# A change to a kernel

A Trainium2 kernel in raw Bass. Each change is traced through the code before it is run; then its result is given, and at the end why.

## The inputs

From the reference program:

~~~python
D_MODEL = 1024
BATCH = 1
SEQ = 512
DEPTH = 1
CHUNK = 64
MIX_WIDTH = D_MODEL
HG_WIDTH = MIX_WIDTH // 2
CONV_WIDTH = MIX_WIDTH - HG_WIDTH
HG_EXPAND = 128
HG_HEADS = HG_WIDTH // HG_EXPAND
HG_DK = HG_EXPAND
HG_DV = HG_WIDTH // HG_HEADS
CONV_K = 3
N_MEM = 256
XA_HEADS = 4
XA_HEAD_DIM = D_MODEL // XA_HEADS
D_FF = ((8 * D_MODEL // 3 + 255) // 256) * 256
IN_COLS = 4 * HG_WIDTH + 3 * CONV_WIDTH
EPS = 1e-6
kernel_name = "hymba_hgrn2_shortconv_macaron_block"
_drawn_inputs = setup_inputs
def setup_inputs(seed: int = 0) -> dict:
    key = jax.random.key(seed)
    ks = iter(jax.random.split(key, 32))
    def nrm(shape, scale):
        return jax.random.normal(next(ks), shape, jnp.float32) * scale
    def gain(shape):
        return 1.0 + nrm(shape, 0.02)
    L = DEPTH
    return {
        "x": nrm((BATCH, SEQ, D_MODEL), 1.0),
        "mem": nrm((BATCH, N_MEM, D_MODEL), 1.0),
        "ffn1_norm": gain((L, D_MODEL)),
        "ffn1_w_gu": nrm((L, D_MODEL, 2 * D_FF), D_MODEL ** -0.5),
        "ffn1_w_down": nrm((L, D_FF, D_MODEL), D_FF ** -0.5),
        "mix_norm": gain((L, D_MODEL)),
        "w_in": nrm((L, D_MODEL, IN_COLS), D_MODEL ** -0.5),
        "lb_logits": nrm((DEPTH + 1, HG_WIDTH), 0.5),
        "hg_norm": gain((L, HG_DV)),
        "conv_w": nrm((L, CONV_K, CONV_WIDTH), CONV_K ** -0.5),
        "conv_norm": gain((L, CONV_WIDTH)),
        "w_out": nrm((L, MIX_WIDTH, D_MODEL), MIX_WIDTH ** -0.5),
        "xa_norm": gain((L, D_MODEL)),
        "mem_norm": gain((L, D_MODEL)),
        "xa_wq": nrm((L, D_MODEL, D_MODEL), D_MODEL ** -0.5),
        "xa_wkv": nrm((L, D_MODEL, 2 * D_MODEL), D_MODEL ** -0.5),
        "xa_wo": nrm((L, D_MODEL, D_MODEL), D_MODEL ** -0.5),
        "ffn2_norm": gain((L, D_MODEL)),
        "ffn2_w_gu": nrm((L, D_MODEL, 2 * D_FF), D_MODEL ** -0.5),
        "ffn2_w_down": nrm((L, D_FF, D_MODEL), D_FF ** -0.5),
        "final_norm": gain((D_MODEL,)),
    }
def setup_inputs(seed=0):
    import zlib
    import numpy as np
    out = dict(_drawn_inputs(seed))
    spreads = {}
    factors = {'ffn1_norm': 5.079,
     'lb_logits': 3.118,
     'hg_norm': 8.0,
     'conv_norm': 4.782,
     'xa_norm': 8.0,
     'mem_norm': 8.0,
     'ffn2_norm': 8.0,
     'final_norm': 2.952}
    for name, (base, spread) in spreads.items():
        noise = np.random.default_rng([zlib.crc32(name.encode()), seed]).standard_normal(out[name].shape)
        drawn = base * np.exp(spread * noise) if base else spread * noise
        out[name] = __import__('jax').numpy.asarray(drawn.astype(out[name].dtype))
    for name, factor in factors.items():
        out[name] = (out[name] * factor).astype(out[name].dtype)
    return out
~~~

## The kernel

This version passes the check below. Parts that the changes do not touch are left out, as marked.

~~~python
import concourse.bass as bass
from concourse import mybir
from contextlib import ExitStack
D = 1024
T = 512
KC = D // 128
FF = 2816
FC = FF // 128
HEADS = 4
CC = 4
M = 256
XH = 4
CHUNK = 128
NCH = T // CHUNK
# ... lines 15 to 17 left out
SLOTS = 4
UNIT = 1024
DOWN_SPLIT = [8, 8, 6]
LEVELS = [64, 32, 16, 8, 4, 2, 1]
NL = len(LEVELS) + 1
MASK_COLS = 64 * len(LEVELS) + 128
PAIR = 258
XW = T + 128
U_FFN1 = 0
N_UP = 2 * FC
N_DOWN = KC * len(DOWN_SPLIT)
U_DOWN1 = U_FFN1 + N_UP
# ... lines 30 to 37 stand in the diff
XA_ORDER = [("q", 0), ("q", 1), ("vx", 0), ("S", 0), ("vx", 1), ("q", 2), ("T", 0), ("q", 3), ("O", 0),
            ("q", 4), ("S", 1), ("q", 5), ("q", 6), ("T", 1), ("S", 2), ("q", 7), ("O", 1), ("T", 2), ("S", 3), ("O", 2)]
XA_OWN = XA_ORDER.index(("T", 2))
XU = {}
_u = U_KT + KC
for _s in XA_ORDER:
# ... lines 44 to 55 left out
Q = T // 2
# ... lines 57 to 59 left out
for _n, _w in (("ffn1", KC), ("mix", KC), ("xa", KC), ("ffn2", KC), ("final", KC), ("mem", KC),
               ("hgn", 1), ("convn", CC), ("convw", 3 * CC), ("lb", 2 * HEADS)):
    PARAMS[_n] = _at
    _at += _w
NPAR = _at
HEAD_START = [1, 7, 12, 17]
HEAD_STEPS = [("A", 0), ("L", 0), ("L", 1), ("L", 2), ("K", 0), ("Q", 0), ("S", 0), ("O", 0), ("N", 0)]
STEPS = [[(kind, h, a) for h in range(HEADS) for r, (kind, a) in enumerate(HEAD_STEPS)
# ... lines 68 to 73 stand in the diff
    u8 = mybir.dt.uint8
    ALU = mybir.AluOpType
    ACT = mybir.ActivationFunctionType
    AX = mybir.AxisListType
    MULT, ADD, SUB = ALU.mult, ALU.add, ALU.subtract
    ctx = ExitStack()
    with ctx:
        def sb(name, shape, dt=f32, where=ctx):
            return where.enter_context(nc.sbuf_tensor(name, shape, dt))
        def sem(name):
            return ctx.enter_context(nc.semaphore(name))
# ... lines 85 to 90 left out
        rstd = sb("rstd", [128, T])
        acc = sb("acc", [128, T])
        sq = sb("sq", [128, 2, T])
        gbuf = sb("gbuf", [128, 2, T])
        u_mem = ExitStack()
        ubuf = sb("ubuf", [128, 2, T], f32, u_mem)
        u_mem.close()
        ubr = sb("ubr", [128, 2, T], f32r)
        convV, convC = ubuf[:, 0, :], ubuf[:, 1, :]
        half_tanh = gbuf[:, 0, :]
        ones = sb("ones", [128, 128])
        ident = sb("ident", [128, 128])
        masks = sb("masks", [128, MASK_COLS], u8)
        levels = sb("levels", [128, len(LEVELS), 128], u8)
        triangles = sb("triangles", [128, 2, 128], u8)
        par = sb("par", [128, NPAR])
        lbs = sb("lbs", [128, 8, HEADS])
        few = sb("few", [128, 2])
        eps, one = few[:, 0:1], few[:, 1:2]
        cols = sb("cols", [128, TT])
        ffn_mem = ExitStack()
        zf = sb("zf", [128, TILES * T], f32, ffn_mem)
        ffn_mem.close()
        zr = sb("zr", [128, TILES * T], f32r, ffn_mem)
        ffn_mem.close()
        def tiles(z, first, n=1):
            return z[:, first * T:(first + n) * T]
        def by_k(ap):
# ... lines 119 to 131 left out
        cat_h = sb("cat_h", [128, KC, T], f32r)
        cat_l = sb("cat_l", [128, KC, T], f32r)
        mix_mem = ExitStack()
        qf = sb("qf", [128, 2, 2 * T], f32, mix_mem)
        gb = sb("gb", [128, 2, T], f32, mix_mem)
# ... lines 137 to 140 left out
        X = sb("X", [128, 3 * XW + 256], f32, mix_mem)
# ... lines 142 to 145 left out
        S = sb("S", [128, NCH - 1, 128], f32, mix_mem)
        osq = sb("osq", [128, T], f32, mix_mem)
        onrm = sb("onrm", [128, T], f32, mix_mem)[:, :]
        convU = sb("convU", [128, 2 + T], f32, mix_mem)
        convO = sb("convO", [128, CC, T], f32, mix_mem)
        mix_mem.close()
        def by_chunk(ap):
            return ap.rearrange("p (g c t) -> p g c t", g=2, c=2)
# ... lines 154 to 165 stand in the diff
        eb = both[:, :, 1:TT:2, :]
        kd_eb = both[:, :, 0:TT:3, :]
        eb_kd = both[:, :, 1:3, :]
        lf_in = in_pairs(lf)[:, :, 1:257].rearrange("p g (c t) -> p g c t", c=2)
        b_in = b[:, :].rearrange("p (g c w) -> p g c w", g=2, c=2)[:, :, :, 0:128]
        def half_of(a, s):
            at_, m = XW * x_slot(a) + 128 * s, LEVELS[a]
            return X[:, at_:at_ + T].rearrange("p (i n s m) -> p i n s m", i=NCH, s=2, m=m)[:, :, :, s, :]
        def level_of(a):
            m, first = LEVELS[a], X[:, XW * x_slot(a):XW * x_slot(a) + 1]
            return bass.AP(first.tensor, first.offset, [list(first.ap[0]), [128 + m, 2], [2 * m, T // (2 * m)], [1, m]])
        def keys_of(a, g):
            at_ = XW * x_slot(a) + 256 * g + 128
            return X[:, at_:at_ + 128]
        def queries_of(a, g):
            at_, m = XW * x_slot(a) + 256 * g, LEVELS[a]
            halves = X[:, at_:at_ + 2 * (256 + m)].rearrange("p (s w) -> p s w", s=2)[:, :, 0:128]
# ... lines 183 to 185 left out
        upper = gbuf[:, :, :].rearrange("p a t -> p (a t)")[:, 0:128 * len(LEVELS)]
        lower = ubr[:, :, :].rearrange("p a t -> p (a t)")[:, 0:128 * len(LEVELS)]
# ... lines 188 to 210 left out
        o_bank = ctx.enter_context(nc.psum_tensor("o_bank", [128, 512], f32))
# ... lines 212 to 242 left out
        unit_used = sem("unit_used")
        group_read = sem("group_read")
# ... lines 245 to 250 left out
        rms_ready = sem("rms_ready")
# ... lines 252 to 262 left out
        act_out = sem("act_out")
        silu_done = sem("silu_done")
        lf_ready = sem("lf_ready")
        diff_ready = sem("diff_ready")
        exp_ready = sem("exp_ready")
        score_in = sem("score_in")
# ... lines 269 to 275 left out
        o_read = sem("o_read")
        osq_ready = sem("osq_ready")
        cat_new = sem("cat_new")
        cat_hi = sem("cat_hi")
        cat_lo = sem("cat_lo")
# ... lines 281 to 321 left out
        def pcol(name, i):
            return par[:, PARAMS[name] + i:PARAMS[name] + i + 1]
        DIFFS = len(LEVELS) + 1
        EXPS = DIFFS + 1
        FN = {s_: i for i, s_ in enumerate([s_ for s_ in MIX_SLOTS if s_[0] in "qfg"])}
        SN = {s_: i for i, s_ in enumerate([s_ for s_ in MIX_SLOTS if s_[0] in "qg"])}
# ... lines 328 to 331 left out
        for kind, i in MIX_SLOTS:
# ... lines 333 to 340 left out
        G_V = SLOT_GROUP[MIX_SLOTS.index(("v", 0))]
# ... lines 342 to 354 left out
        for steps_ in STEPS:
            n_uses += [(kind, h) for kind, h, _ in steps_ if kind in ("Q", "S", "N")]
        n_uses += ["conv", "mem", "xa"]
        n_uses += [(kind, i) for kind, i in XA_ORDER + [("T", 3), ("O", 3)] if kind in ("T", "O")]
        n_uses += ["ffn2", "final"]
        N = {n: i for i, n in enumerate(n_uses)}
        roots = [n for n in n_uses if isinstance(n, str) or n[0] == "N"]
        R = {n: i for i, n in enumerate(roots)}
        def x_slot(a):
# ... lines 364 to 369 stand in the diff
            sp.dma_start(par[:, :], params).then_inc(par_loaded, 16)
            for k in range(KC):
                sp.dma_start(x[:, k, :], x_t[k, :, :]).then_inc(x_loaded[k], 16)
                if k + 1 >= 2 and k + 1 < KC:
                    sp.dma_start(raw[:, :, 128 * k + 128:128 * k + 256],
                                 w_all[0:SLOTS, :, 128 * k + 128:128 * k + 256].rearrange("u p n -> p u n"))\
                      .then_inc(piece_loaded[k + 1], 16)
            sp.dma_start(gbuf[:, :, :].rearrange("p a t -> p (a t)")[:, 0:MASK_COLS], consts_mask)\
              .then_inc(mask_loaded, 16)
            sp.dma_start(ident[:, :], ident_d).then_inc(ident_loaded, 16)
            def whole(first, last):
                with sp.Fori(first // SLOTS, last // SLOTS) as i:
                    for c in range(SLOTS):
                        sp.wait_ge(lo_ready, i * SLOTS + (c - SLOTS + 1))
                        sp.dma_start(raw[:, c, :], w_all[bass.ds(i * SLOTS + c, 1), :, :].rearrange("a p n -> p (a n)"))\
# ... lines 385 to 413 left out
        def _(pool):
            def lo(slot):
                for k in range(0, KC, 2):
                    two = slice(128 * k, 128 * k + 256)
                    ins = nc.gpsimd.tensor_tensor(wl[:, slot, two], raw[:, slot, two], wh[:, slot, two].bitcast(f32), SUB)
# ... lines 419 to 424 left out
            def add_up(u0, which, j):
# ... lines 426 to 428 left out
                pool.dma_start(raw[:, 2 * p + 1, :], w_all[u, :, :], accum_op=ADD).then_inc(up_added[p], 16)
# ... lines 430 to 438 left out
        def _(act):
            def hi(u):
                slot = u % SLOTS
                act.wait_ge(raw_loaded[slot], u // SLOTS * 16)
                act.wait_ge(unit_used, u + 1 - SLOTS)
                nc.scalar.activation(wh[:, slot, :], raw[:, slot, :], ACT.Copy).then_inc(hi_ready, 1)
# ... lines 445 to 447 left out
            def ahead_loop(first, i4, c):
                u = first + c + SLOTS
                slot = u % SLOTS
                act.wait_ge(raw_loaded[slot], i4 * (16 // SLOTS) + 16 * (u // SLOTS))
                act.wait_ge(unit_used, i4 + (u + 1 - SLOTS))
                nc.scalar.activation(wh[:, slot, :], raw[:, slot, :], ACT.Copy).then_inc(hi_ready, 1)
            def square(src, n):
                if n >= 2:
                    act.wait_ge(sq_added, n - 1)
                nc.scalar.activation(sq[:, n % 2, :], src, ACT.Square).then_inc(sq_ready, 1)
            def new_x(phase, m, qn, split=True, i=None):
# ... lines 459 to 461 left out
                if split:
                    name = ["ffn1", "mix", "xa", "ffn2"][phase]
                    if i is None:
                        dst, gcol = xh[:, m, :], pcol(name, m)
                    else:
                        dst = xh[:, bass.ds(i * 4 + m, 1), :].rearrange("p a t -> p (a t)")
                        gcol = par[:, bass.ds(i * 4 + (gain[name] + m), 1)]
                    nc.scalar.activation(dst, xs, ACT.Copy, scale=gcol).then_inc(x_hi, 1)
# ... lines 470 to 473 left out
            def link(ins):
                own[0] += 1
                ins.then_inc(act_step, 1)
                act.wait_ge(act_step, own[0])
            def inverse_root(name, dst, src, width):
                if name not in ("ffn1", "mixcol"):
                    act.preload_act_table_set("natural_log_exp_and_others")
                act.wait_ge(n_done, N[name] + 1)
                link(nc.scalar.activation(dst, src, ACT.Ln, bias=eps, scale=1.0 / width))
                nc.scalar.activation(dst, dst, ACT.Exp, scale=-0.5).then_inc(rms_ready, 1)
            def ffn(norm, which):
# ... lines 485 to 487 left out
                def silu(j):
                    act.wait_ge(group_read, g0 + 2 * j + 5)
                    nc.scalar.activation(gbuf[:, j % 2, :], gbuf[:, j % 2, :], ACT.Silu).then_inc(silu_ready, 1)
                def silu_new(j):
# ... lines 492 to 494 left out
                    nc.scalar.activation(gbuf[:, j % 2, :], bank[(g0 + 2 * j) % 4][:, :], ACT.Silu).then_inc(silu_ready, 1)
                def x_split(i):
# ... lines 497 to 501 left out
                    nc.scalar.activation(xh[:, 2 * i:2 * i + 2, :], xn[:, 2 * i:2 * i + 2, :], ACT.Copy).then_inc(xn_hi, 1)
                def t_split(o):
                    act.wait_ge(t_new, 4 * which + o + 1)
                    nc.scalar.activation(t_h[o], t_f[o], ACT.Copy).then_inc(t_hi, 1)
                def a22_split(p, at, used):
                    act.wait_ge(a22_loaded[p], at)
                    act.wait_ge(unit_used, used)
                    nc.scalar.activation(a22_h[p], a22[p], ACT.Copy).then_inc(a22_hi, 1)
                def g2_split(u, at, used):
                    slot = u % SLOTS
                    act.wait_ge(up_added[slot // 2], at)
                    act.wait_ge(unit_used, used)
                    nc.scalar.activation(wh[:, slot, :], raw[:, slot, :], ACT.Copy).then_inc(hi_ready, 1)
                def pair(j, i=None):
# ... lines 516 to 520 left out
                    nc.scalar.activation(sum_h, sums, ACT.Copy).then_inc(sums_hi, 1)
                    act.wait_ge(r1_done, n + 1)
                    nc.scalar.activation(p1[p], E_bank[p], ACT.Copy).then_inc(p1_kept, 1)
# ... lines 524 to 538 left out
                    nc.scalar.activation(p5, c_bank[p], ACT.Copy).then_inc(p5_kept, 1)
                    act.wait_ge(r6_done, n + 1)
                    nc.scalar.activation(v2, E_bank[p], ACT.Copy).then_inc(v2_kept, 1)
                    act.wait_ge(gate_made, n + 1)
                    nc.scalar.activation(gbuf[:, p, :], gbuf[:, p, :], ACT.Silu).then_inc(silu_ready, 1)
                def hid_split(n):
                    if n == NF // 2 - 1:
                        act.wait_ge(group_read, g0 + P_UNIT + 4)
                    nc.scalar.activation(tiles(zr, 2 * n, 2), tiles(zf, HID + 2 * n, 2), ACT.Copy).then_inc(hid_hi, 2)
                def hid_last(j):
                    act.wait_ge(group_read, g0 + 2 * j + 2 + 4)
                    nc.scalar.activation(hid(j)[0], ubuf[:, j % 2, :], ACT.Copy).then_inc(hid_hi, 1)
# ... lines 551 to 624 left out
                else:
                    for m in range(KC):
                        for c in range(nd):
                            ahead(ud + m * nd + c)
                        if m < KC - 1:
                            new_x(phase, m, qn, False)
                            nc.scalar.activation(x[:, m, :], x[:, m, :], ACT.Copy, scale=pcol("final", m))\
# ... lines 632 to 638 left out
            for k in range(KC):
                ks = slice(128 * k, 128 * k + 128)
                if k > 0:
                    act.wait_ge(piece_loaded[k], 16)
                    ins = nc.scalar.activation(wh[:, :, ks], raw[:, :, ks], ACT.Copy)
# ... lines 644 to 648 left out
                nc.scalar.activation(xh[:, k, :], x[:, k, :], ACT.Copy, scale=pcol("ffn1", k)).then_inc(x_hi, 1)
                if k > 0:
                    square(x[:, k - 1, :], Q_X0 + k - 1)
            square(x[:, KC - 1, :], Q_X0 + KC - 1)
            act.wait_ge(consts_ready, 3)
            act.wait_ge(lb_diff, 1)
# ... lines 655 to 670 stand in the diff
                if kind == "L" and (h, a) != (0, 0):
                    decays(h, a)
                if kind == "K":
                    act.wait_ge(diff_ready, DIFFS * (h + 1))
                    nc.scalar.activation(eb_kd, eb_kd, ACT.Exp).then_inc(exp_ready, 1)
                    nc.scalar.activation(kd_eb, b_in, ACT.Exp).then_inc(exp_ready, 1)
                if kind == "O":
                    act.wait_ge(o_done, h + 1)
# ... lines 679 to 693 stand in the diff
                        act.wait_ge(act_out, FN[kind, c] + 1)
                    else:
                        nc.scalar.activation(by_chunk(half_tanh), buf, ACT.Tanh).then_inc(act_out, 1)
# ... lines 697 to 703 stand in the diff
                    act.wait_ge(group_read, SLOT_GROUP[at] + 5)
                    square(convO[:, c, :], Q_CONV + c)
            inverse_root("conv", osq[:, :], n_bank[:, :], 128 * CC)
            for c in range(CC):
                act.wait_ge(cat_new, HEADS + c + 1)
                nc.scalar.activation(cat_h[:, HEADS + c, :], convO[:, c, :], ACT.Copy).then_inc(cat_hi, 1)
# ... lines 710 to 714 left out
            for m in range(KC):
                ahead(U_WOUT + m)
                if m == 1:
                    inverse_root("mem", rstd[:, 0:M], n_bank[:, 0:M], D)
                new_x(2, m, Q_X2)
                for k in range(2 * (m - 2), 2 * (m - 1)) if 2 <= m < 6 else ():
                    act.wait_ge(mem_norm, k + 1)
                    nc.scalar.activation(mh[:, k, :], memf[:, k, :], ACT.Copy).then_inc(mem_hi, 1)
            for g in range(KC):
                ahead(U_KT + g)
                if g == 3:
                    inverse_root("xa", rstd[:, :], n_bank[:, :], D)
                act.wait_ge(unit_used, U_KT + g + 1)
                nc.scalar.activation(kTh[:, g, :], bank[(G_KT + g) % 4][:, 0:M], ACT.Copy).then_inc(kv_hi, 1)
            for kind, i in XA_ORDER + [("T", 3), ("O", 3)]:
# ... lines 730 to 734 left out
                if kind == "vx":
# ... lines 736 to 738 left out
                    for t in range(2):
                        nc.scalar.activation(vxh[:, t, 512 * i:512 * i + 512], bank[(XG["vx", i] + t) % 4][:, :],
                                             ACT.Copy).then_inc(kv_hi, 1)
                if kind == "S":
                    act.wait_ge(xmax_ready, i + 1)
                    if i > 0:
                        act.wait_ge(n_done, N["T", i - 1] + 1)
# ... lines 746 to 749 left out
                if kind == "T":
                    act.wait_ge(n_done, N["T", i] + 1)
                    for t, bk in enumerate((o_bank, n_bank)):
                        nc.scalar.activation(pTh[:, t, :], bk[:, :], ACT.Copy).then_inc(pt_hi, 1)
                if kind == "O":
                    act.wait_ge(n_done, N["O", i] + 1)
                    for d, bk in enumerate((o_bank, n_bank)):
                        nc.scalar.activation(cat_h[:, 2 * i + d, :], bk[:, :], ACT.Copy).then_inc(cat_hi, 1)
# ... lines 758 to 763 left out
            for h, bk in enumerate((n_bank, o_bank)):
                act.wait_ge(x_half, h + 1)
                nc.scalar.activation(sq[:, 1, HALVES[h]], x[:, KC - 1, HALVES[h]], ACT.Square).then_inc(sq_half, 1)
                act.wait_ge(n_done, N["final"] + h + 1)
                link(nc.scalar.activation(rstd[:, HALVES[h]], bk[:, HALVES[h]], ACT.Ln, bias=eps, scale=1.0 / D))
                nc.scalar.activation(rstd[:, HALVES[h]], rstd[:, HALVES[h]], ACT.Exp, scale=-0.5).then_inc(rms_ready, 1)
        @block.vector
        def _(dve):
            steps = [0]
            def link(ins):
                steps[0] += 1
                ins.then_inc(dve_step, 1)
                dve.wait_ge(dve_step, steps[0])
                return ins
# ... lines 778 to 782 left out
            V_.memset(rstd[:, :], 0.0).then_inc(group_read, 4)
# ... lines 784 to 791 left out
            V_.tensor_tensor(lbs[:, 2, :], l1, lbs[:, 0, :], SUB).then_inc(lb_diff, 1)
# ... lines 793 to 805 left out
            def add_squares(n, off=0):
# ... lines 807 to 809 left out
                V_.tensor_tensor(acc[:, :], acc[:, :], sq[:, n % 2, :], ADD).then_inc(sq_added, 1)
            def norm_of(name):
                dve.wait_ge(rms_ready, R[name] + 1)
# ... lines 813 to 819 left out
            def update_x(m, g, u, scale, i=None, nd=1):
# ... lines 821 to 823 left out
                V_.scalar_tensor_tensor(out=xs, in0=bank[(g + m) % 4][:, :], scalar=scale, in1=xs,
                                        op0=MULT, op1=ADD).then_inc(group_read, 1)
# ... lines 826 to 849 left out
            def ffn(norm, which):
# ... lines 851 to 857 left out
                def up(j):
                    dve.wait_ge(unit_used, u0 + 2 * j + 2)
                    V_.scalar_tensor_tensor(out=ubuf[:, j % 2, :], in0=bank[(g0 + 2 * j + 1) % 4][:, :], scalar=-1.0,
                                            in1=rstd[:, :], op0=MULT, op1=MULT).then_inc(group_read, 1)
                def hid_old(j):
                    dve.wait_ge(group_read, g0 + 2 * j + 2 + 4)
                    dve.wait_ge(silu_ready, hb + j + 1)
                    V_.tensor_tensor(tiles(zf, HID + j), ubuf[:, j % 2, :], gbuf[:, j % 2, :], MULT).then_inc(hid_new, 1)
                def hid_direct(j, dst):
                    dve.wait_ge(unit_used, u0 + 2 * j + 2)
                    dve.wait_ge(silu_ready, hb + j + 1)
                    V_.scalar_tensor_tensor(out=dst, in0=bank[(g0 + 2 * j + 1) % 4][:, :], scalar=-1.0,
                                            in1=gbuf[:, j % 2, :], op0=MULT, op1=MULT).then_inc(group_read, 2)
# ... lines 871 to 873 left out
                def x_low(i):
                    dve.wait_ge(xn_hi, 4 * which + i + 1)
                    two = slice(2 * i, 2 * i + 2)
                    V_.tensor_tensor(xl[:, two, :], xn[:, two, :], xh[:, two, :].bitcast(f32), SUB).then_inc(xn_lo, 2)
                B11, B12, B21, B22 = xn[:, 0:4, 0:Q], xn[:, 0:4, Q:T], xn[:, 4:8, 0:Q], xn[:, 4:8, Q:T]
                def t_make(o):
                    if o == 0:
                        dve.wait_ge(xn_new, KC * which + KC)
                        ins = V_.tensor_tensor(t_f[0], B11, B12, SUB)
                    elif o == 1:
                        dve.wait_ge(t_new, 4 * which + 1)
                        ins = V_.scalar_tensor_tensor(out=t_f[1], in0=t_f[0], scalar=-1.0, in1=B22, op0=MULT, op1=SUB)
                    elif o == 2:
                        ins = V_.tensor_tensor(t_f[2], B22, B12, SUB)
                    else:
                        dve.wait_ge(t_new, 4 * which + 2)
                        ins = V_.scalar_tensor_tensor(out=t_f[3], in0=t_f[1], scalar=-1.0, in1=B21, op0=MULT, op1=SUB)
                    ins.then_inc(t_new, 1)
                def t_low(o):
                    dve.wait_ge(t_hi, 4 * which + o + 1)
                    V_.tensor_tensor(t_l[o], t_f[o], t_h[o].bitcast(f32), SUB).then_inc(t_lo, 1)
                def unit_low(u, off=None):
                    slot = u % SLOTS
                    dve.wait_ge(hi_ready, u + 1 if off is None else off + (u + 1))
                    V_.tensor_tensor(wl[:, slot, :], raw[:, slot, :], wh[:, slot, :].bitcast(f32), SUB).then_inc(lo_ready, 1)
                def sums_make(p, n, refill=True):
                    if refill:
                        dve.wait_ge(sums_lo, n)
                    V_.tensor_tensor(sums[:, 0:T], raw[:, 2 * p + 1, T:2 * T], raw[:, 2 * p, 0:T], ADD).then_inc(s2_made, 1)
                    dve.wait_ge(s2_made, n + 1)
                    V_.tensor_tensor(sums[:, T:2 * T], sums[:, 0:T], raw[:, 2 * p, T:2 * T], ADD).then_inc(sums_made, 1)
                def a22_low(p, n):
                    dve.wait_ge(a22_hi, n + 1)
                    V_.tensor_tensor(a22_l[p], a22[p], a22_h[p].bitcast(f32), SUB).then_inc(a22_lo, 1)
                def sums_low(n):
                    dve.wait_ge(sums_hi, n + 1)
                    V_.tensor_tensor(sum_l, sums, sum_h.bitcast(f32), SUB).then_inc(sums_lo, 1)
# ... lines 911 to 913 left out
                def c22(j, n, u):
# ... lines 915 to 917 left out
                    V_.tensor_tensor(ubuf[:, p, Q:T], E_bank[p], p5, ADD).then_inc(c22_read, 1)
# ... lines 919 to 923 left out
                def hid21(j, i, n):
                    p = j % 2
                    dve.wait_ge(r4_done, n + 1)
                    ins = V_.tensor_tensor(hid_part(j, i, 0), E_bank[p], gbuf[:, p, 0:Q], MULT)
# ... lines 928 to 931 left out
                def c11(j, n, u):
# ... lines 933 to 935 left out
                    ins = V_.tensor_tensor(gbuf[:, p, 0:Q], b_bank[p], p1[p], ADD)
                    if j == st - 1:
                        ins.then_inc(group_read, 2 * st - 2)
                def c12(j, n):
# ... lines 940 to 942 left out
                    V_.tensor_tensor(gbuf[:, p, Q:T], c_bank[p], v2, ADD).then_inc(gate_made, 1)
# ... lines 944 to 1040 left out
                def hid_low(n):
                    dve.wait_ge(hid_hi, hb + 2 * n + 2)
                    V_.tensor_tensor(tiles(zr, HID + 2 * n, 2), tiles(zf, HID + 2 * n, 2),
                                     tiles(zr, 2 * n, 2).bitcast(f32), SUB).then_inc(hid_lo, 2)
                def hid_last(j):
                    dve.wait_ge(hid_hi, hb + j + 1)
                    V_.tensor_tensor(hid(j)[1], ubuf[:, j % 2, :], hid(j)[0].bitcast(f32), SUB).then_inc(hid_lo, 1)
# ... lines 1048 to 1066 left out
            for k in range(KC):
# ... lines 1068 to 1074 left out
                ins = V_.tensor_tensor(wl[:, :, ks], raw[:, :, ks], wh[:, :, ks].bitcast(f32), SUB)
# ... lines 1076 to 1080 left out
                V_.scalar_tensor_tensor(out=xl[:, k, :], in0=x[:, k, :], scalar=pcol("ffn1", k),
                                        in1=xh[:, k, :].bitcast(f32), op0=MULT, op1=SUB).then_inc(x_lo, 1)
# ... lines 1083 to 1090 left out
            V_.tensor_scalar(lbs[:, 6, :], lbs[:, 5, :], -1.0, 1.0, MULT, ADD).then_inc(lb_ready, 1)
# ... lines 1092 to 1094 left out
            link(V_.memset(restart[:, :], 1.0))
            V_.memset(in_pairs(restart)[:, :, 0:258:129], 0.0)
            V_.memset(in_pairs(lf)[:, :, 0:258:257], 0.0)
            V_.memset(tri[:, :, :], 0.0)
            V_.memset(attn[:, :, :], 0.0)
            link(V_.memset(convU[:, 0:2], 0.0))
            dve.wait_ge(masks_out, 1)
            for bk, first, n in ((0, 0, 4), (1, 4, 3)):
                ins = V_.tensor_tensor(levels[:, first:first + n, :].rearrange("p a n -> p (a n)"),
                                       upper[:, 128 * first:128 * (first + n)],
                                       score_bank[bk][:, 0:128 * n], ADD)
# ... lines 1106 to 1108 left out
            def differences(h, a):
                m = LEVELS[a]
                if a == 6 or a < 2:
                    if h:
                        dve.wait_ge(score_done, score_no(h - 1, 6 if a == 6 else 4 + a) + 1)
                else:
                    dve.wait_ge(score_done, score_no(h, a - 2) + 1)
                bb = b[:, :].rearrange("p (i w) -> p i w", i=NCH)[:, :, 0:128].rearrange("p i (n s m) -> p i n s m", s=2, m=m)
                mid = bb[:, :, :, 1, 0:1].to_broadcast([128, NCH, 64 // m, m])
                V_.tensor_tensor(half_of(a, 1), bb[:, :, :, 1, :], mid, SUB)
# ... lines 1119 to 1128 stand in the diff
                if s > 0:
                    dve.wait_ge(score_read, s)
                if a < len(LEVELS):
                    mk = levels[:, a, :].rearrange("p (a n) -> p a n", a=1).to_broadcast([128, 2, 128])
                    sc = score_bank[s % 2][:, 0:256].rearrange("p (g n) -> p g n", g=2)
                    V_.copy_predicated(tri[:, :, :], mk, sc).then_inc(score_read, 1)
                else:
                    if h > 0:
                        dve.wait_ge(o_done, h)
                    mk = masks[:, 64 * a:64 * a + 128].rearrange("p (a n) -> p a n", a=1).to_broadcast([128, TT, 128])
# ... lines 1139 to 1141 left out
                    mk = triangles[:, :, :].rearrange("p (a c) n -> p a c n", a=1).to_broadcast([128, 2, 2, 128])
                    both_ways = tri[:, :, :].rearrange("p g (c n) -> p g c n", c=1).to_broadcast([128, 2, 2, 128])
                    V_.copy_predicated(attn[:, :, :].rearrange("p (g c) n -> p g c n", g=2), mk, both_ways)\
                        .then_inc(attn_ready, 1)
            def step(kind, h, a):
                if kind == "A":
                    dve.wait_ge(lf_ready, h + 1)
                    link(V_.tensor_tensor_scan(b[:, :], restart[:, :], lf[:, :], 0.0, MULT, ADD))
                    if h == 0:
                        differences(h, 0)
                        differences(h, 1)
                if kind == "L":
                    if a == 0:
                        dve.wait_ge(k_ready, h + 1)
                        dve.wait_ge(silu_done, SN["q", h] + 1)
# ... lines 1157 to 1174 stand in the diff
                    V_.tensor_tensor(kd, kd, f_of(h), MULT).then_inc(kd_ready, 1)
                if kind == "Q":
                    take_scores(h, 6)
                    take_scores(h, 7)
                    V_.tensor_tensor(q_of(h), q_of(h), eb, MULT).then_inc(qd_ready, 1)
                    dve.wait_ge(n_done, N["Q", h] + 1)
                    V_.tensor_copy(kdT[:, :, :], n_bank[:, :].rearrange("p (t k) -> p t k", t=TT))\
                        .then_inc(kdT_ready, 1)
                if kind == "S":
                    dve.wait_ge(n_done, N["S", h] + 1)
                    for c in range(NCH - 1):
                        u = n_bank[:, 128 * c:128 * c + 128]
                        if c == 0:
                            ins = V_.tensor_copy(S[:, 0, :], u)
                        else:
                            ins = V_.scalar_tensor_tensor(out=S[:, c, :], in0=S[:, c - 1, :],
                                                          scalar=chunk_of(eb, c)[:, CHUNK - 1:CHUNK] if c % 2
                                                          else chunk_of(eb, c)[:, 0:1],
# ... lines 1193 to 1215 stand in the diff
                        dve.wait_ge(o_done, c - 1)
                    if kind == "g":
# ... lines 1218 to 1226 stand in the diff
                            last = V_.scalar_tensor_tensor(out=dst if p else mirrored(dst), in0=by_chunk(src)[:, :, p, :],
# ... lines 1228 to 1246 stand in the diff
                elif c == 0:
                    dve.wait_ge(rms_ready, R["mixcol"] + 1)
                    clear()
                elif c == 3:
                    dve.wait_ge(unit_used, U_MIX + at + 1)
                    for t in range(TT):
                        V_.tensor_scalar(V[:, t, :], bank[(G_V + t) % 4][:, :], cols[:, t:t + 1], None, MULT)\
                            .then_inc(group_read, 1)
                if at == V_SLOT:
                    dve.wait_ge(v_turned, 1)
                    V_.tensor_copy(V[:, 0, :], o_bank[:, :]).then_inc(v_ready, 1)
                for st in STEPS[at]:
                    step(*st)
# ... lines 1260 to 1268 stand in the diff
                    link(V_.tensor_scalar(convV, convU[:, 2:], w[2], None, MULT))
                    link(V_.scalar_tensor_tensor(out=convV, in0=convU[:, 1:1 + T], scalar=w[1],
                                                 in1=convV, op0=MULT, op1=ADD))
                    link(V_.scalar_tensor_tensor(out=convV, in0=convU[:, 0:T], scalar=w[0],
                                                 in1=convV, op0=MULT, op1=ADD))
                    link(V_.tensor_tensor(convV, convV, rstd[:, :], MULT))
                if kind == "B":
                    add_squares(Q_CONV + c)
            dve.wait_ge(rms_ready, R["conv"] + 1)
            for c in range(CC + 1):
                if c < CC:
                    V_.scalar_tensor_tensor(out=convO[:, c, :], in0=convO[:, c, :], scalar=pcol("convn", c),
                                            in1=osq[:, :], op0=MULT, op1=MULT).then_inc(cat_new, 1)
                if c > 0:
                    dve.wait_ge(cat_hi, HEADS + c)
                    V_.tensor_tensor(cat_l[:, HEADS + c - 1, :], convO[:, c - 1, :],
                                     cat_h[:, HEADS + c - 1, :].bitcast(f32), SUB).then_inc(cat_lo, 1)
            clear()
            V_.memset(rstd[:, M:2 * M], 0.0).then_inc(msq_added, 1)
            for k in range(KC):
                dve.wait_ge(msq_ready, k + 1)
                dve.wait_ge(msq_added, k + 1)
                V_.tensor_tensor(rstd[:, M:2 * M], rstd[:, M:2 * M], msq[:, k % 2, :], ADD).then_inc(msq_added, 1)
            for m in range(KC):
                update_x(m, G_WOUT, U_WOUT, 1.0)
                if m == 2:
                    dve.wait_ge(rms_ready, R["mem"] + 1)
                for k in range(2 * (m - 2), 2 * (m - 1)) if 2 <= m < 6 else ():
                    V_.scalar_tensor_tensor(out=memf[:, k, :], in0=memf[:, k, :], scalar=pcol("mem", k),
                                            in1=rstd[:, 0:M], op0=MULT, op1=MULT).then_inc(mem_norm, 1)
                chunk_lo(2, m, Q_X2)
                for k in range(2 * (m - 2), 2 * (m - 1)) if 2 <= m < 6 else ():
                    dve.wait_ge(mem_hi, k + 1)
                    V_.tensor_tensor(ml[:, k, :], memf[:, k, :], mh[:, k, :].bitcast(f32), SUB).then_inc(mem_lo, 1)
# ... lines 1303 to 1307 left out
            for kind, i in XA_ORDER + [("T", 3), ("O", 3)]:
                if kind == "q":
                    g = XG["q", i]
                    dve.wait_ge(unit_used, XU["q", i] + 1)
                    V_.tensor_tensor(gbuf[:, i % 2, :], bank[g % 4][:, :], rstd[:, :], MULT).then_inc(group_read, 1)
                    dve.wait_ge(q_hi, i + 1)
                    slot = (i // 2) % 2
                    V_.tensor_tensor(qhl[:, slot, 1, i % 2, :], gbuf[:, i % 2, :], qhl[:, slot, 0, i % 2, :].bitcast(f32),
                                     SUB).then_inc(q_lo, 1)
                if kind == "vx":
                    for t in range(2):
                        cs = slice(512 * i, 512 * i + 512)
                        dve.wait_ge(kv_hi, KC + 2 * i + t + 1)
                        V_.tensor_tensor(vxl[:, t, cs], bank[(XG["vx", i] + t) % 4][:, :],
                                         vxh[:, t, cs].bitcast(f32), SUB).then_inc(group_read, 1)
# ... lines 1323 to 1338 left out
                if kind == "O":
                    for d, bk in enumerate((o_bank, n_bank)):
                        dve.wait_ge(cat_hi, KC + 2 * i + d + 1)
                        V_.tensor_tensor(cat_l[:, 2 * i + d, :], bk[:, :], cat_h[:, 2 * i + d, :].bitcast(f32), SUB)\
                            .then_inc(cat_lo, 1)
# ... lines 1344 to 1347 left out
            for h in range(2):
# ... lines 1349 to 1353 left out
                V_.scalar_tensor_tensor(out=xs, in0=bank[(G_DOWN2 + KC - 1 + h) % 4][:, HALVES[h]], scalar=-0.5, in1=xs,
                                        op0=MULT, op1=ADD).then_inc(x_half, 1)
                dve.wait_ge(rms_ready, R["final"] + h + 1)
# ... lines 1357 to 1368 left out
        def _(pe):
# ... lines 1370 to 1375 left out
            def group(u, g, x_phase=None, src=(xh, xl), cols_=T, ready=None, release=None):
                slot = u % SLOTS
# ... lines 1378 to 1389 left out
            def n_wait(name):
# ... lines 1391 to 1395 left out
                elif prev[0] == "S":
                    pe.wait_ge(S_ready, (NCH - 1) * (prev[1] + 1))
                elif prev[0] == "T":
                    pe.wait_ge(pt_lo, 2 * prev[1] + 2)
                elif prev[0] == "O":
                    pe.wait_ge(cat_lo, KC + 2 * prev[1] + 2)
                else:
                    pe.wait_ge(rms_ready, R[prev] + 1)
# ... lines 1404 to 1563 left out
            def turn_v(t):
# ... lines 1565 to 1568 left out
                nc.tensor.matmul(o_bank[:, :], swap.bitcast(f32), V[:, t, :], start=True, stop=True).then_inc(v_turned, 1)
            def step(kind, h, a):
                if kind in ("L", "K", "Q"):
                    first = {"L": 2 * a - 2, "K": 4, "Q": 6}[kind]
                    for l in range(first, min(first + 2, NL)) if first >= 0 else ():
                        s = score_no(h, l)
                        sc = score_bank[s % 2]
                        if l < len(LEVELS):
                            pe.wait_ge(score_in, len(LEVELS) * h + l + 1)
# ... lines 1578 to 1759 left out
            together(U_WO, G_WO, {0: xa_steps(("T", 2), ("S", 3)), 1: xa_steps(("O", 2)),
                                  2: xa_steps(("T", 3)), 3: xa_steps(("O", 3))}, KC)
# ... lines 1762 to 1765 left out
def _pack_weights(w):
# ... lines 1767 to 1784 left out
    first = {"q": 0, "f": 4, "g": 12, "B": 16, "C": 20, "u": 24}
    for at, (kind, c) in enumerate(MIX_SLOTS):
# ... lines 1787 to 1828 left out
~~~

## The check

Each version is built for the chip and then run in the instruction-level simulator with its race detector on. The run must end, and the outputs must be finite and agree with the reference within bounds. A version can fail by a data race, a semaphore race, a deadlock, NaN or inf, wrong values, a read of memory that it has not written, or a refusal by the build. The simulator fills memory that was never written with NaN and refuses most reads of bytes that still belong to an earlier tile.

## Change 1, to the kernel above

~~~diff
--- before.py
+++ after.py
@@ -30,8 +30,8 @@
 U_MIX = U_DOWN1 + N_DOWN
 MIX_SLOTS = [("f", 0), ("q", 0), ("v", 0), ("v", 1), ("v", 2), ("v", 3),
              ("f", 1), ("q", 1), ("g", 0), ("C", 0), ("u", 0), ("f", 2),
-             ("B", 0), ("q", 2), ("f", 3), ("g", 1), ("C", 1), ("u", 1),
-             ("q", 3), ("g", 2), ("g", 3), ("B", 1), ("C", 2), ("u", 2), ("B", 2), ("C", 3), ("u", 3), ("B", 3)]
+             ("q", 2), ("B", 0), ("f", 3), ("g", 1), ("q", 3), ("C", 1),
+             ("u", 1), ("g", 2), ("g", 3), ("B", 1), ("C", 2), ("u", 2), ("B", 2), ("C", 3), ("u", 3), ("B", 3)]
 V_SLOT = MIX_SLOTS.index(("v", 3)) + 1
 U_WOUT = U_MIX + len(MIX_SLOTS)
 U_KT = U_WOUT + KC
@@ -68,6 +68,7 @@
           if HEAD_START[h] + r - (h == 0 and r == 0) == at] for at in range(len(MIX_SLOTS))]
 for _s in STEPS:
     _s.sort(key=lambda st: st[0] == "N")
+NORMED = [[h for kind, h, _ in (STEPS[at - 1] if at else []) if kind == "N"] for at in range(len(MIX_SLOTS))]
 def block_kernel(nc, w_all, x_t, mem_t, params, consts_mask, ident_d, out):
     f32 = mybir.dt.float32
     f32r = mybir.dt.float32r
@@ -154,12 +155,15 @@
         def mirrored(ap):
             *outer, (step, n) = [list(d) for d in ap.ap]
             return bass.AP(ap.tensor, ap.offset + step * (n - 1), outer + [[-step, n]])
-        def four(h):
-            return qf[:, h % 2, :].rearrange("p (g s t) -> p g s t", g=2, s=4)
         def q_of(h):
-            return four(h)[:, :, 0:4:3, :]
+            flat = qf[:, h % 2, 0:1]
+            return bass.AP(flat.tensor, flat.offset, [list(flat.ap[0]), [256, 2], [T + 128, 2], [1, 128]])
         def f_of(h):
-            return four(h)[:, :, 1:3, :]
+            flat = qf[:, h % 2, T:T + 1]
+            return bass.AP(flat.tensor, flat.offset, [list(flat.ap[0]), [256, 2], [128 - T, 2], [1, 128]])
+        def f_turned(h):
+            flat = qf[:, h % 2, 128:129]
+            return bass.AP(flat.tensor, flat.offset, [list(flat.ap[0]), [256, 2], [T - 128, 2], [1, 128]])
         def in_pairs(t_):
             return t_[:, :].rearrange("p (g w) -> p g w", g=2)
         kd = both[:, :, 0:TT:2, :]
@@ -364,6 +368,8 @@
             return 2 if a == 6 else a % 2
         def score_no(h, a):
             return NL * h + a
+        def made(a):
+            return {4: 5, 5: 6, 6: 4}[a] if a >= 4 else a
         block = ctx.enter_context(nc.Block())
         @block.sync
         def _(sp):
@@ -655,16 +661,18 @@
             nc.scalar.activation(lbs[:, 1:3, :], lbs[:, 1:3, :], ACT.Exp).then_inc(lb_exp, 1)
             ffn("ffn1", 0)
             def decays(h, a):
-                for l in range(2 * a, 2 * a + 2 if a < 2 else len(LEVELS)):
-                    act.wait_ge(diff_ready, DIFFS * h + l + 1)
+                for l in ((0, 1), (2, 3, 6), (4, 5))[a]:
+                    act.wait_ge(diff_ready, DIFFS * h + made(l) + 1)
                     nc.scalar.activation(level_of(l), level_of(l), ACT.Exp).then_inc(exp_ready, 1)
             def step(kind, h, a):
-                f = f_of(h)
+                f = f_turned(h)
                 if kind == "A":
                     act.preload_act_table_set("natural_log_exp_and_others")
                     act.wait_ge(lb_ready, 1)
                     link(nc.scalar.activation(f, f, ACT.Identity, bias=lbs[:, 5, h:h + 1], scale=lbs[:, 6, h:h + 1]))
-                    nc.scalar.activation(lf_in, f, ACT.Ln).then_inc(lf_ready, 1)
+                    nc.scalar.activation(lf_in[:, :, 1, :], f[:, :, 0, :], ACT.Ln)
+                    nc.scalar.activation(lf_in[:, :, 0, :], f[:, :, 1, :], ACT.Ln).then_inc(lf_ready, 1)
+                    act.wait_ge(lf_ready, h + 1)
                     nc.scalar.activation(f, f, ACT.Identity, bias=one, scale=-1.0).then_inc(k_ready, 1)
                     if h == 0:
                         decays(h, 0)
@@ -679,15 +687,13 @@
                     nc.scalar.activation(osq[:, :], o_bank[:, :], ACT.Square).then_inc(osq_ready, 1)
                 if kind == "N":
                     inverse_root(("N", h), osq[:, :], n_bank[:, :], 128)
-                    act.wait_ge(cat_new, h + 1)
-                    nc.scalar.activation(cat_h[:, h, :], onrm, ACT.Copy).then_inc(cat_hi, 1)
             for at, (kind, c) in enumerate(MIX_SLOTS):
                 if at == 0:
                     inverse_root("mix", rstd[:, :], n_bank[:, :], D)
                 if at == 1:
                     inverse_root("mixcol", cols[:, :], n_bank[:, 0:TT], D)
                 if kind in "qfg":
-                    buf = {"q": q_of, "f": f_of, "g": lambda h: by_chunk(gb[:, h % 2, :])}[kind](c)
+                    buf = {"q": q_of, "f": f_turned, "g": lambda h: by_chunk(gb[:, h % 2, :])}[kind](c)
                     act.wait_ge(group_read, SLOT_GROUP[at] + 5)
                     if kind == "f":
                         nc.scalar.activation(buf, buf, ACT.Sigmoid).then_inc(act_out, 1)
@@ -697,7 +703,10 @@
                 ahead(U_MIX + at)
                 for st in STEPS[at]:
                     step(*st)
-                if at == len(MIX_SLOTS) - 2:
+                for h in NORMED[at]:
+                    act.wait_ge(cat_new, h + 1)
+                    nc.scalar.activation(cat_h[:, h, :], onrm, ACT.Copy).then_inc(cat_hi, 1)
+                if at == len(MIX_SLOTS) - 1:
                     act.wait_ge(cat_lo, HEADS)
                     act.dma_start(memf[:, :, :], mem_t).then_inc(mem_loaded, 16)
                 if kind == "B":
@@ -1119,10 +1128,11 @@
                 V_.tensor_tensor(half_of(a, 0), mid, bb[:, :, :, 0, :], SUB).then_inc(diff_ready, 1)
             def factors(h, a):
                 m = LEVELS[a]
-                qk = qf[:, h % 2, :].rearrange("p (i z n s m) -> p i z n s m", i=NCH, z=2, s=2, m=m)
-                dve.wait_ge(exp_ready, EXPS * h + a + 1)
-                V_.tensor_tensor(half_of(a, 1), half_of(a, 1), qk[:, :, 1, :, 1, :], MULT)
-                V_.tensor_tensor(half_of(a, 0), half_of(a, 0), qk[:, :, 0, :, 0, :], MULT).then_inc(score_in, 1)
+                first, slot = qf[:, h % 2, 0:1], X[:, XW * x_slot(a):XW * x_slot(a) + 1]
+                qk = bass.AP(first.tensor, first.offset, [list(first.ap[0]), [2 * m, T // (2 * m)], [T + m, 2], [1, m]])
+                level = bass.AP(slot.tensor, slot.offset, [list(slot.ap[0]), [2 * m, T // (2 * m)], [128 + m, 2], [1, m]])
+                dve.wait_ge(exp_ready, EXPS * h + made(a) + 1)
+                V_.tensor_tensor(level, level, qk, MULT).then_inc(score_in, 1)
             def take_scores(h, a):
                 s = score_no(h, a)
                 dve.wait_ge(score_done, s + 1)
@@ -1157,18 +1167,18 @@
                     if (h, a) != (0, 0):
                         differences(h, 2 * a)
                         differences(h, 2 * a + 1)
-                    if a == 2:
-                        differences(h, 6)
                     if a > 0:
                         take_scores(h, 2 * a - 2)
                         take_scores(h, 2 * a - 1)
                     factors(h, 2 * a)
                     factors(h, 2 * a + 1)
+                    if a == 1:
+                        differences(h, 6)
                     if a == 2:
                         factors(h, 6)
+                        last = in_pairs(b)[:, :, 128:257:128].rearrange("p g (c t) -> p g c t", t=1)
+                        V_.tensor_tensor(eb_kd, last.to_broadcast([128, 2, 2, 128]), b_in, SUB).then_inc(diff_ready, 1)
                 if kind == "K":
-                    last = in_pairs(b)[:, :, 128:257:128].rearrange("p g (c t) -> p g c t", t=1)
-                    V_.tensor_tensor(eb_kd, last.to_broadcast([128, 2, 2, 128]), b_in, SUB).then_inc(diff_ready, 1)
                     take_scores(h, 4)
                     take_scores(h, 5)
                     dve.wait_ge(exp_ready, EXPS * (h + 1))
@@ -1193,23 +1203,38 @@
                                                           in1=u, op0=MULT, op1=ADD)
                         ins.then_inc(S_ready, 1)
                         dve.wait_ge(S_ready, (NCH - 1) * h + c + 1)
-                if kind == "N":
-                    dve.wait_ge(rms_ready, R["N", h] + 1)
-                    for c in range(2):
-                        out_ = by_chunk(onrm)[:, :, c, :]
-                        last = V_.tensor_tensor(out_ if c else mirrored(out_), by_chunk(o_bank[:, :])[:, :, c, :],
-                                                by_chunk(osq[:, :])[:, :, c, :], MULT)
-                    last.then_inc(o_read, 1)
-                    dve.wait_ge(o_read, h + 1)
-                    dve.wait_ge(silu_done, SN["g", h] + 1)
-                    V_.scalar_tensor_tensor(out=onrm, in0=onrm, scalar=pcol("hgn", 0),
-                                            in1=gb[:, h % 2, :], op0=MULT, op1=MULT).then_inc(cat_new, 1)
-                    dve.wait_ge(cat_hi, h + 1)
-                    V_.tensor_tensor(cat_l[:, h, :], onrm, cat_h[:, h, :].bitcast(f32), SUB)\
-                        .then_inc(cat_lo, 1)
+            def normed(h):
+                dve.wait_ge(rms_ready, R["N", h] + 1)
+                for c in range(2):
+                    out_ = by_chunk(onrm)[:, :, c, :]
+                    last = V_.tensor_tensor(out_ if c else mirrored(out_), by_chunk(o_bank[:, :])[:, :, c, :],
+                                            by_chunk(osq[:, :])[:, :, c, :], MULT)
+                last.then_inc(o_read, 1)
+                dve.wait_ge(o_read, h + 1)
+                dve.wait_ge(silu_done, SN["g", h] + 1)
+                V_.scalar_tensor_tensor(out=onrm, in0=onrm, scalar=pcol("hgn", 0),
+                                        in1=gb[:, h % 2, :], op0=MULT, op1=MULT).then_inc(cat_new, 1)
+                dve.wait_ge(cat_hi, h + 1)
+                V_.tensor_tensor(cat_l[:, h, :], onrm, cat_h[:, h, :].bitcast(f32), SUB)\
+                    .then_inc(cat_lo, 1)
+            def silu(kind, c):
+                dve.wait_ge(act_out, FN[kind, c] + 1)
+                if kind == "g":
+                    dst = gb[:, c % 2, :]
+                    V_.scalar_tensor_tensor(out=dst, in0=half_tanh, scalar=1.0, in1=dst, op0=ADD, op1=MULT)\
+                        .then_inc(silu_done, 1)
+                else:
+                    for p in range(2):
+                        dst = q_of(c)[:, :, p, :]
+                        last = V_.scalar_tensor_tensor(out=dst, in0=by_chunk(half_tanh)[:, :, p, :], scalar=1.0,
+                                                       in1=dst, op0=ADD, op1=MULT)
+                    last.then_inc(silu_done, 1)
+            rstd_twice = gbuf[:, 1, :]
+            link(V_.tensor_tensor(rstd_twice, rstd[:, :], rstd[:, :], MULT))
             for at, (kind, c) in enumerate(MIX_SLOTS):
                 g = SLOT_GROUP[at]
                 src = bank[g % 4][:, :]
+                silu_late = kind == "g" or kind == "q" and ("L", c, 0) not in STEPS[at]
                 if kind in "qfg":
                     dve.wait_ge(unit_used, U_MIX + at + 1)
                     if kind == "q" and c >= 2:
@@ -1218,9 +1243,6 @@
                         dst = gb[:, c % 2, :]
                         V_.scalar_tensor_tensor(out=dst, in0=src, scalar=0.5, in1=rstd[:, :], op0=MULT, op1=MULT)\
                             .then_inc(group_read, 1)
-                        dve.wait_ge(act_out, FN[kind, c] + 1)
-                        V_.scalar_tensor_tensor(out=dst, in0=half_tanh, scalar=1.0, in1=dst, op0=ADD, op1=MULT)\
-                            .then_inc(silu_done, 1)
                     else:
                         for p in range(2):
                             dst = (q_of if kind == "q" else f_of)(c)[:, :, p, :]
@@ -1228,19 +1250,14 @@
                                                            scalar=0.5 if kind == "q" else 1.0,
                                                            in1=by_chunk(rstd[:, :])[:, :, p, :], op0=MULT, op1=MULT)
                         last.then_inc(group_read, 1)
-                    if kind == "q":
-                        dve.wait_ge(act_out, FN[kind, c] + 1)
-                        for p in range(2):
-                            dst = q_of(c)[:, :, p, :]
-                            last = V_.scalar_tensor_tensor(out=dst, in0=by_chunk(half_tanh)[:, :, p, :], scalar=1.0,
-                                                           in1=dst, op0=ADD, op1=MULT)
-                        last.then_inc(silu_done, 1)
+                    if not silu_late and kind == "q":
+                        silu(kind, c)
                 elif kind == "B":
                     dve.wait_ge(unit_used, U_MIX + at + 1)
                     V_.tensor_tensor(convO[:, c, :], src, convV, MULT).then_inc(group_read, 1)
                 elif kind == "C":
                     dve.wait_ge(unit_used, U_MIX + at + 1)
-                    V_.tensor_tensor(convC, src, rstd[:, :], MULT).then_inc(group_read, 1)
+                    V_.tensor_tensor(convC, src, rstd_twice, MULT).then_inc(group_read, 1)
                 elif kind == "u":
                     dve.wait_ge(unit_used, U_MIX + at + 1)
                     V_.tensor_tensor(convU[:, 2:], src, convC, MULT).then_inc(group_read, 1)
@@ -1260,9 +1277,10 @@
                 if at == V_SLOT:
                     dve.wait_ge(v_turned, 2)
                     V_.tensor_copy(V[:, 2, :], o_bank[:, :]).then_inc(v_ready, 1)
-                if kind == "C":
-                    dve.wait_ge(group_read, g + 5)
-                    link(V_.tensor_tensor(convC, convC, rstd[:, :], MULT))
+                if silu_late:
+                    silu(kind, c)
+                for h in NORMED[at]:
+                    normed(h)
                 if kind == "u":
                     dve.wait_ge(group_read, g + 5)
                     w = [pcol("convw", CC * k + c) for k in range(3)]
~~~

### Trace

1. Hunks in order.
 - `MIX_SLOTS`: q2 and B0 swap (12, 13), q3 moves from 18 to 16, C1/u1 move to 17/18. f3 (14), g1 (15) and everything from g2 (19) stay.
 - `NORMED`: heads whose "N" step sits in the previous slot.
 - `q_of`, `f_of`, `f_turned`: new layout of `qf`.
 - `made`: order of `diff_ready`/`exp_ready` per level.
 - ACT `decays`, step A (two Ln and a wait), the `cat_h` copy moved to `NORMED`, the `mem_t` DMA one slot later.
 - DVE `factors` merged into one instruction; level 6 and the `eb_kd` difference made earlier.
 - DVE `normed` and `silu` split out; `rstd_twice` in `gbuf[:, 1, :]`; the two-step C product becomes one, and its wait and link are removed.

2. `STEPS` by hand from `HEAD_START = [1, 7, 12, 17]`. Head 0: A 0, L 2-4, K 5, Q 6, S 7, O 8, N 9. Head 1: A 7, L 8-10, K 11, Q 12, S 13, O 14, N 15. Head 2: A 12, L 13-15, K 16, Q 17, S 18, O 19, N 20. Head 3: A 17, L 18-20, K 21, Q 22, S 23, O 24, N 25. `NORMED` is therefore 10, 16, 21, 26. Every q slot (1, 7, 12, 16) precedes its L0 slot (2, 8, 13, 18), so `silu_late` is true for all q and g.

3. Layout of `qf`, per half of 1024. `q_of` starts at 0, 640, 256, 896 for chunks 0 to 3. `f_of` starts at 512, 128, 768, 384. The eight blocks of 128 are disjoint. `f_turned` starts at 128, 512, 384, 768, so its index 0 is `f_of` index 1. The Ln lines write `lf_in[:, :, 1, :]` from `f[:, :, 0, :]`, which undoes the turn. The values match.

4. `factors`: formerly half s=0 used z=0 and half s=1 used z=1. The new `qk` reads n·2m and T+m+n·2m; `level` addresses n·2m and 128+m+n·2m, exactly `half_of(a, 0)` and `half_of(a, 1)`. Each has three free dims of counts T/(2m), 2, m. Chunk 0 has q at 0 and f at 512, chunk 1 f at 128 and q at 640, as the old z order had it. Equal.

5. Does `made` agree with the issue order? DVE makes 0, 1, then 2, 3, 6, then 4, 5, then `eb_kd`. Positions 4, 5, 6 for levels 6, 4, 5 match `{4: 5, 5: 6, 6: 4}`. ACT's `decays` walks (0,1), (2,3,6), (4,5), so `exp_ready` has the same order. In L1 DVE needs exps 2 and 3 before issuing difference 6, and ACT produces those before waiting for 6: no cycle. Level 6 uses X slot 2, freed by `score_done` of the previous head's level 6 (Q at 6, 12, 17 against L1 at 9, 14, 19).

6. Early `eb_kd`: written in L2 at 4, 10, 15, 20. The previous head's `eb` is last read in S at 7, 13, 18, where DVE waits on `S_ready`; `kd` is past the `n_done` wait in Q. Closed.

7. Does q3 at 16 overwrite head 1's q? `dve.wait_ge(o_done, c - 1)` needs 2, and O of head 1 is at 14. f3 stays at 14, after `kd` times f at 11. Closed without a cycle.

8. `silu` and `half_tanh`: each `silu` comes in its own slot, before the `group_read` increment that lets ACT run the next Tanh. `silu_done` follows `SN`, which is built from the new `MIX_SLOTS`. For `normed`, `osq` is rewritten at O (14, 19, 24) after slots 10, 16, 21; `gb` is overwritten at 19 and 20, after 10 and 16. ACT waits on `cat_new` after its own Tanh and steps, and `ahead` has already split later units. At 27 ACT waits for `cat_lo` 4, supplied at 26. No deadlock appears.

9. `rstd_twice` takes `gbuf[:, 1, :]`; `upper` covers 896 columns of `gbuf` but is consumed in setup earlier on DVE. The f slot at 0 reads `rstd` with only a `unit_used` wait in the printed loop, so the mix root's wait must stand in omitted lines before it, and so before the new product, which stands directly before the loop. The write is linked. src·rstd² equals the old product.

10. Now the removed block of C. Formerly `dve.wait_ge(group_read, g + 5)` and a `link` ended the slot, so `convC` had landed before u. Now C writes `convC` with `.then_inc(group_read, 1)`, and u, after only `dve.wait_ge(unit_used, U_MIX + at + 1)`, reads `convC`. Both are DVE instructions. The Trainium skill's page on VectorE warns that the DRAIN does not make a same-engine read-after-write safe, and that a semaphore is the ordering. What else orders each pair?
 - Slot 9 to 10: L1 of head 1 makes differences after C and waits on their Exps in `factors`. Covered through ACT.
 - Slot 17 to 18: A of head 3 runs the linked scan after C. Covered.
 - Slot 22 to 23: Q of head 3 has two `take_scores` with a `score_read` wait between; the level-7 tail is partly left out, but the wait counts the first one's increment, issued after C2. Covered.
 - Slot 25 to 26: `STEPS[25]` holds only ("N", 3).

11. Slot 25 closely. DVE's `step` no longer has an "N" branch, so it issues nothing. `silu_late` is false, `NORMED[25]` is empty because `STEPS[24]` is O, and `V_SLOT` is 6. The next DVE instruction is therefore `V_.tensor_tensor(convU[:, 2:], src, convC, MULT)` in slot 26, with `normed(3)` only after it.

12. Could `unit_used` carry the order? u3's bank is `bank[g % 4]`, whose previous user is group g−4, in slot 22; C3 is group g−1. Reusing the bank needs no completion of C3. PE's wait lines inside `group` are left out, but a four-bank ring has no need to wait for g−1. The weight splits come from ACT and Pool in this phase. So nothing printed orders C3's write against u3's read. Other dependent DVE pairs here do get waits: `group_read, g + 5` before the taps, and links between taps.

13. Weighing. The layout, level order, moved norms and slot reorder close. The open fault is the back-to-back write and read of `convC` in slots 25 and 26, on every schedule without a semaphore between them. The race detector is expected to report it, as a read-after-write in SBUF. The residual doubt is the hidden PE waits and how same-engine pairs are judged.

Verdict before the run: it fails with a data race (chance of passing: 23 in 100).

### Result

The version failed with a data race.

~~~text
RaceCondition: Single-core race (core 0)
READ(ubuf) without proper synchronization with prior op WRITE(ubuf) which is DVE instruction #537, but this READ is only synchronized with DVE instructions through #535.
Prior Instruction I-2858 : DVE TensorTensor wait:S[unit_used]>=94 out=[dt.float32@ubuf_set+512:[[1024, 128], [1, 512]]] in=[dt.float32@bank1_set:[[512, 128], [1, 512]], dt.float32@gbuf_set+512:[[1024, 128], [1, 512]]] op=AluOpType.mult  update:S[group_read]++1
Current Instruction I-2860 : DVE TensorTensor wait:S[unit_used]>=95 out=[dt.float32@convU_set+2:[[514, 128], [1, 512]]] in=[dt.float32@bank2_set:[[512, 128], [1, 512]], dt.float32@ubuf_set+512:[[1024, 128], [1, 512]]] op=AluOpType.mult  update:S[group_read]++1
~~~

## Trying a fix

Steps 10 to 12 found it. I-2858, DVE #537, is C3 (`unit_used` 68+25+1 = 94) writing `convC`, `ubuf` at +512; I-2860 is u3 (95) reading it, synchronized only through #535. Restoring C's `group_read` wait covers all four pairs.

~~~diff
--- before.py
+++ after.py
@@ -1278,4 +1278,6 @@
                     dve.wait_ge(v_turned, 2)
                     V_.tensor_copy(V[:, 2, :], o_bank[:, :]).then_inc(v_ready, 1)
+                if kind == "C":
+                    dve.wait_ge(group_read, g + 5)
                 if silu_late:
                     silu(kind, c)
~~~

In a C slot `g + 5` counts C's own `group_read` increment, as it did in the passing version, so `convC` has landed before u reads it. The increment is already issued when DVE waits, so no deadlock arises. The single product with `rstd_twice` stays. The remaining risk is a fault after I-2860 that the stop hid, such as in `normed(3)`, the later `mem_t` DMA or the accuracy bounds; the printed lines suggest none. Chance of passing: 90 in 100.

The patched version passed the check.

The passing run confirms that waiting for C's own `group_read` increment clears the reported race; the patched version was not run on a chip. The patch cures the fault: one deleted wait returns, while the single product with `rstd_twice` and the removed `link` stay as the change made them. It gives up the unguarded issue of u behind C in slots 25 and 26. The u branch, just before its product, was another place to mend.

## Why change 1 failed

The deciding rule comes from the message and the VectorE page: a read-after-write between two DVE instructions, with no explicit drain between them, needs a semaphore. In the passing kernel two things closed every C slot: `dve.wait_ge(group_read, g + 5)` before the second product, and the `link` around it, so `convC` had landed before u. That page measured stale data for a small statistic and for a read of the tail just written. Here both operations stream 512 columns from the start, so harm on a chip is not run and unsettled.

The trace in hindsight. Steps 10 to 12 decided it, and they hold: step 10 asked what else orders each C/u pair, step 11 showed that one slot has nothing between, and step 12 ruled out `unit_used`. The run stopped at that pair and reported none at slots 9, 17 and 22. Step 12 rested on the PE waits in `group`, which are left out; the result settles that doubt, since the read counts as unsynchronized despite its `unit_used` wait. Step 9's mix root's wait, in omitted lines, is not what stopped this run, and the patched version keeps the `rstd_twice` line printed in change 1 and passes, so it raises no fault there.

To carry over. When a change deletes a wait or link that followed a DVE write, as in this merge of two products, list each later DVE reader and find, slot by slot, an explicit drain or a wait that cannot be met before the write has completed, be it on the write's own increment, on that of a later DVE instruction or, as from slot 9 to 10, through another engine; the slot with no steps in between is the one to check first.
